# A change to a kernel

A Trainium2 kernel in raw Bass. Each change is traced through the code before it is run; then its result is given, and at the end why.

## The inputs

From the reference program:

~~~python
D_MODEL = 1024
BATCH = 1
SEQ = 256
DEPTH = 2
GRID_W = 64
A_HEADS = 4
A_DH = 64
B_HEADS = 8
B_DH = 64
NA_MAX_ROWS = 8
NA_COLS = 16
T5_BUCKETS = 32
T5_MAX_DIST = 128
Q_BLOCK = 128
C_HEADS = 4
C_DK = 128
C_DV = 256
C_GATE_RANK = 16
C_GATE_NORM = 16.0
C_CHUNK = 64
N_GROUPS = 4
EXP_PER_GROUP = 8
N_EXPERTS = N_GROUPS * EXP_PER_GROUP
TOP_K_IN_GROUP = 2
D_EXPERT = 512
EPS = 1e-6
MIX_WIDTH = A_HEADS * 2 * A_DH + B_HEADS * B_DH
EV_IN = 3 * A_HEADS * 2 * A_DH + 3 * B_HEADS * B_DH
OD_SIZES = (C_HEADS * C_DK, C_HEADS * C_DK, C_HEADS * C_DV, C_HEADS * C_DV, C_GATE_RANK, C_GATE_RANK)
OD_IN = sum(OD_SIZES)
N_EVEN = (DEPTH + 1) // 2
N_ODD = DEPTH // 2
kernel_name = "hybrid_diffattn_natten_gla_hmoe"
_drawn_inputs = setup_inputs
def setup_inputs(seed: int = 0) -> dict:
    key = jax.random.key(seed)
    ks = jax.random.split(key, 26)
    nrm = lambda k, shape, scale: jax.random.normal(k, shape, jnp.float32) * scale
    gain = lambda k, shape: 1.0 + nrm(k, shape, 0.02)
    return {
        'x': nrm(ks[0], (BATCH, SEQ, D_MODEL), 1.0),
        't5_bias': nrm(ks[1], (T5_BUCKETS, A_HEADS), 0.5),
        'norm_mix': gain(ks[2], (DEPTH, D_MODEL)),
        'norm_ffn': gain(ks[3], (DEPTH, D_MODEL)),
        'norm_final': gain(ks[4], (D_MODEL,)),
        'ev_w_in': nrm(ks[5], (N_EVEN, D_MODEL, EV_IN), D_MODEL ** -0.5),
        'ev_lambda': nrm(ks[6], (N_EVEN, 4, A_DH), 0.1),
        'ev_subln': gain(ks[7], (N_EVEN, 2 * A_DH)),
        'ev_rpb': nrm(ks[8], (N_EVEN, B_HEADS, 2 * NA_MAX_ROWS - 1, 2 * NA_COLS - 1), 0.5),
        'ev_w_out': nrm(ks[9], (N_EVEN, MIX_WIDTH, D_MODEL), MIX_WIDTH ** -0.5),
        'od_w_in': nrm(ks[10], (N_ODD, D_MODEL, OD_IN), D_MODEL ** -0.5),
        'od_w_gk_fwd': nrm(ks[11], (N_ODD, C_GATE_RANK, C_HEADS * C_DK), C_GATE_RANK ** -0.5),
        'od_b_gk_fwd': nrm(ks[12], (N_ODD, C_HEADS * C_DK), 0.1),
        'od_w_gk_bwd': nrm(ks[13], (N_ODD, C_GATE_RANK, C_HEADS * C_DK), C_GATE_RANK ** -0.5),
        'od_b_gk_bwd': nrm(ks[14], (N_ODD, C_HEADS * C_DK), 0.1),
        'od_out_norm': gain(ks[15], (N_ODD, C_DV)),
        'od_w_out': nrm(ks[16], (N_ODD, C_HEADS * C_DV, D_MODEL), (C_HEADS * C_DV) ** -0.5),
        'moe_w_grp': nrm(ks[17], (DEPTH, D_MODEL, N_GROUPS), D_MODEL ** -0.5),
        'moe_b_grp': nrm(ks[18], (DEPTH, N_GROUPS), 0.01),
        'moe_w_exp': nrm(ks[19], (DEPTH, D_MODEL, N_EXPERTS), D_MODEL ** -0.5),
        'moe_b_exp': nrm(ks[20], (DEPTH, N_EXPERTS), 0.01),
        'moe_w_gate': nrm(ks[21], (DEPTH, N_EXPERTS, D_MODEL, D_EXPERT), D_MODEL ** -0.5),
        'moe_w_up': nrm(ks[22], (DEPTH, N_EXPERTS, D_MODEL, D_EXPERT), D_MODEL ** -0.5),
        'moe_w_down': nrm(ks[23], (DEPTH, N_EXPERTS, D_EXPERT, D_MODEL), D_EXPERT ** -0.5),
    }
def setup_inputs(seed=0):
    import zlib
    import numpy as np
    out = dict(_drawn_inputs(seed))
    spreads = {}
    factors = {'norm_final': 2.869, 'od_b_gk_fwd': 2.71, 'od_out_norm': 3.193, 'moe_b_exp': 3.342}
    for name, (base, spread) in spreads.items():
        noise = np.random.default_rng([zlib.crc32(name.encode()), seed]).standard_normal(out[name].shape)
        drawn = base * np.exp(spread * noise) if base else spread * noise
        out[name] = __import__('jax').numpy.asarray(drawn.astype(out[name].dtype))
    for name, factor in factors.items():
        out[name] = (out[name] * factor).astype(out[name].dtype)
    return out
~~~

## The kernel

This version passes the check below. Parts that the changes do not touch are left out, as marked.

~~~python
from contextlib import ExitStack
import math
import concourse.bass as bass
import numpy as np
from concourse import mybir
OUTS = ["out"]
P = 128
F32 = mybir.dt.float32
I32 = mybir.dt.int32
ALU = mybir.AluOpType
ACT = mybir.ActivationFunctionType
AX_X = mybir.AxisListType.X
SEQ, D = 256, 1024
TILES = SEQ // P
KT = D // P
EPS = 1e-6
HALF = 512
# ... lines 18 to 21 left out
ROWS = SEQ // GRID_W
# ... lines 23 to 25 left out
C_HEADS, C_DK, C_DV, C_RANK, C_CHUNK = 4, 128, 256, 16, 64
# ... lines 27 to 31 left out
FT = D_EXPERT // P
QUARTER = D // 4
LAST_PARTS = ((0, 2), (2, 3), (3, 4))
KINDS = ("gate", "up", "down")
LIGHT, LIGHT_SLOTS = 3, 32
HEAVY, HEAVY_SLOTS = 2, 64
ROUND_SLOTS = LIGHT * LIGHT_SLOTS
# ... lines 39 to 41 left out
LIGHT_GROUPS = LIGHT_EXPERTS // GROUP
EARLY_GROUPS = LIGHT_GROUPS - 1
HEAVY_ROUND = 2 * EARLY_GROUPS
ROUNDS = HEAVY_ROUND + 3
LAST = ROUNDS - 1
MOE_GROUPS = LIGHT_GROUPS + 1
MAX_EXTRA = SEQ // LIGHT_SLOTS - 1
UNIT = 8 * HALF
IN_UNITS = 6
# ... lines 51 to 85 left out
def distance_rows(t5_bias):
    rel = np.arange(2 * SEQ) - (SEQ - 1)
    half, exact = T5_BUCKETS // 2, T5_BUCKETS // 4
# ... lines 89 to 93 left out
    at = P - 1 + np.arange(3 * P)[None, :] - np.arange(P)[:, None]
# ... lines 95 to 101 left out
        for rows, blocks in ((slice(0, EDGE_Q), (2 * t, 2 * t + 1)), (slice(EDGE_Q, P), (2, 1))):
# ... lines 103 to 128 left out
    for m, at in enumerate((0, 32)):
# ... lines 130 to 135 left out
def build(nc, A, out):
    ctx = ExitStack()
    with ctx:
        def sb(name, shape, dt=F32):
            return ctx.enter_context(nc.sbuf_tensor("sb_" + name, shape, dt))
        def sem(name):
            return ctx.enter_context(nc.semaphore(name))
        ctx.enter_context(nc.allow_non_contiguous_dma(reason="small strided constants"))
        x = sb("x", [P, TILES, D])
        hn = sb("hn", [P, TILES, D])
# ... lines 146 to 151 left out
        psum = ctx.enter_context(nc.psum_tensor("psum", [P, 8, HALF], F32))
        unit = [weights[:, u * UNIT:(u + 1) * UNIT] for u in range(IN_UNITS + 3)]
        SLOT = {"gate": 0, "up": 3, "down": 6}
        arena = weights[:, IN_UNITS * UNIT:]
        held = arena[:, 3 * UNIT:4 * UNIT]
        held_down = arena[:, 4 * UNIT:5 * UNIT]
        used = [0]
        def carve(n):
            used[0] += n
            assert used[0] <= ARENA, used[0]
            return arena[:, used[0] - n:used[0]]
        ident = cst[:, C_IDENT:C_IDENT + 128]
        tri = [cst[:, C_TRIF:C_TRIF + 128], cst[:, C_TRIB:C_TRIB + 128]]
        before = cst[:, C_RANKU:C_RANKU + 128]
# ... lines 166 to 178 left out
        gain = params[:, 0:4 * KT].rearrange("p (n j) -> p n j", n=4)
# ... lines 180 to 190 left out
        used[0] = 0
# ... lines 192 to 212 left out
        used[0] = 0
# ... lines 214 to 217 left out
        lg = carve(4 * HALF).rearrange("p (c n) -> p c n", c=4)
        GATE_ROW = 32
# ... lines 220 to 223 left out
        assert used[0] >= 3 * UNIT
        wgk = carve(HALF)
        wgf = carve(KT * (GATE_ROW + C_RANK)).rearrange("p (j c) -> p j c", j=KT)
        assert used[0] <= 4 * UNIT
        inv_row.append(carve(SEQ))
        att = carve(HALF)
        attm = carve(3 * SEQ).rearrange("p (b n) -> p b n", b=3)
        ktok = carve(2 * HALF).rearrange("p (b t m n) -> p b t m n", b=2, t=2, m=2)
        state = carve(2 * 2 * 3 * C_DV).rearrange("p (b m c n) -> p b m c n", b=2, m=2, c=3)
        o1 = hn
        lastg = tiny(2 * C_HEADS * 4).rearrange("p (m h c) -> p m h c", m=2, h=C_HEADS)
# ... lines 235 to 243 stand in the diff
        rt_b = carve(TILES * 32).rearrange("p (t c) -> p t c", t=TILES)
        rt_oh = carve(TILES * 4).rearrange("p (t c) -> p t c", t=TILES)
        rt_sel = carve(TILES * 8).rearrange("p (t c) -> p t c", t=TILES)
        rt_o1 = carve(TILES * 8).rearrange("p (t c) -> p t c", t=TILES)
        rt_o2 = carve(TILES * 8).rearrange("p (t c) -> p t c", t=TILES)
# ... lines 249 to 258 left out
        rt_from = carve(3 * LIGHT_EXPERTS).rearrange("p (k e) -> p k e", k=3)
        rt_c = carve(20)
        gfin = held[:, 0:D]
        y = hn
        in_full = [sem(f"in_full{c}") for c in range(IN_UNITS)]
        out_full = sem("out_full")
# ... lines 265 to 270 stand in the diff
        third_psum, third_done, third_scat, third_added = (
            sem("third_psum"), sem("third_done"), sem("third_scat"), sem("third_added"))
        x_loaded = [sem(f"x_loaded{t}") for t in range(TILES)]
        ident_loaded = sem("ident_loaded")
        cst_loaded = sem("cst_loaded")
# ... lines 276 to 296 left out
        proj_psum = sem("proj_psum")
# ... lines 298 to 322 left out
        class PassSems:
            def __init__(self, name, started, apart, held):
                self.started = started
                self.apart = apart
                self.held = held
                self.full = {kind: sem(f"{name}_{kind}_full") for kind in KINDS}
                self.used = {kind: sem(f"{name}_{kind}_used") for kind in KINDS}
                self.sel_done = sem(name + "_sel_done")
                self.gselT_psum = sem(name + "_gselT_psum")
# ... lines 332 to 337 stand in the diff
                self.hidT_done = sem(name + "_hidT_done")
                self.y0_psum = sem(name + "_y0_psum")
                self.y0_done = sem(name + "_y0_done")
                self.y1_done = sem(name + "_y1_done")
                self.scat_psum = sem(name + "_scat_psum")
                self.x_added = sem(name + "_x_added")
        main = PassSems("main", 0, {"gate": 1, "up": LIGHT, "down": 1 + LIGHT}, {"gate": 1, "up": 0, "down": 1})
        more = PassSems("more", 1, {"gate": 0, "up": 0, "down": 0}, {"gate": 0, "up": 0, "down": 0})
        past_if = sem("past_if")
# ... lines 347 to 354 stand in the diff
        def x_blocks(t, r):
            if (t, r) == (1, 0):
                return hid.rearrange("p (j t) -> p j t", j=4)
            return hT[:, 4 * r:4 * r + 4, t * P:(t + 1) * P]
        PROJ_UNITS = 12
        PAIR_BANKS = (2, 3, 0, 1)
        def head_A(h, t):
            at = (2 * (h % 2) + t) * P
            return psum[:, 6 + h // 2, at:at + P]
        MAIN_COLS = (slice(0, EDGE), slice(GRID_W - EDGE, GRID_W))
        MID_COLS = (slice(EDGE, EDGE + MIDDLE), slice(EDGE + MIDDLE, EDGE + 2 * MIDDLE))
# ... lines 366 to 371 left out
        OUT_HEADS = (slice(0, 2), slice(2, 3), slice(3, 4))
# ... lines 373 to 380 left out
        def _(sp):
            arena_free = ((o_psum, 8 + B_PAIRS), (o1T_done, 4))
            def mixer_weights(layer):
                for c in range(IN_UNITS):
                    if layer == 1:
                        sp.wait_ge(main.used[KINDS[c // 3]], ROUNDS)
                    at = 0
                    if layer == 0 and c == 0:
                        for b in range(2):
                            sp.dma_start(unit[c][:, at:at + D], w_ins[layer][c][:, at:at + D]
                                         ).then_inc(first_full[b], 16)
                            at += D
                    sp.dma_start(unit[c][:, at:UNIT], w_ins[layer][c][:, at:UNIT]).then_inc(in_full[c], 16)
                    if layer == 0 and c == 2:
                        sp.dma_start(lamrow, A["ev_lambda"].rearrange("l a d -> l (a d)").partition_broadcast(P)
                                     ).then_inc(tables_loaded, 16)
                        sp.dma_start(spread.rearrange("p t n -> p (t n)"), A["token_spread"]).then_inc(tables_loaded, 16)
                        sp.dma_start(biasA.rearrange("p h c -> p (h c)"),
                                     A["distance_rows"].rearrange("p h c -> p (h c)")).then_inc(tables_loaded, 16)
                if layer == 0:
# ... lines 401 to 409 stand in the diff
                    at = m * GATE_ROW
                    sp.dma_start(wgk[at:at + C_RANK, :], A[w][0]).then_inc(gates_loaded, 16)
                    sp.dma_start(wgk[at + C_RANK:at + C_RANK + 1, :], A[b]).then_inc(gates_loaded, 16)
            def final_gain():
                sp.dma_start(gfin, A["norm_final"].rearrange("(a n) -> a n", a=1).partition_broadcast(P)
                             ).then_inc(gfin_loaded, 16)
            def known(layer, kind, e, dst, done_sem):
# ... lines 417 to 438 stand in the diff
                        sp.wait_ge(quarter_used, 3 * layer + part + 1)
                    else:
                        sp.wait_ge(main.used["gate"], layer * ROUNDS + 1)
                    rows = slice(part * 2 * HALF, (part + 1) * 2 * HALF)
                    for k in range(1, LIGHT):
                        src = A["moe_w_gate"][layer, LIGHT + k].rearrange("(p j) n -> p (j n)", p=P)
                        sp.dma_start(unit[SLOT["gate"] + k][:, rows], src[:, rows]
                                     ).then_inc(main.full["gate"] if part == 3 else held_full, 16)
# ... lines 447 to 456 stand in the diff
            def later_round(layer, s, n, r, columns=False):
                if r == HEAVY_ROUND:
                    es = [expert_at(LIGHT_EXPERTS + k) for k in range(HEAVY)]
                else:
                    place = (r if r < HEAVY_ROUND else r - 1) * LIGHT
                    es = [expert_at(place + k) for k in range(LIGHT)]
                for kind in KINDS:
                    sp.wait_ge(s.used[kind], n)
                    w = A["moe_w_" + kind][layer]
                    if columns and kind == "up":
                        for half in range(2):
                            at = slice(half * 4 * HALF, (half + 1) * 4 * HALF)
                            for k, e in enumerate(es):
                                src = w[bass.ds(e, 1)].rearrange("e (p j) n -> p (e j n)", p=P)
                                sp.dma_start(unit[SLOT[kind] + k][:, at], src[:, at]).then_inc(last_up[half], 16)
                        continue
                    if columns and kind == "down":
                        for i, (first, end) in enumerate(LAST_PARTS):
                            at = slice(first * FT * QUARTER, end * FT * QUARTER)
                            for k, e in enumerate(es):
                                src = w[bass.ds(e, 1)].rearrange("e p n -> p (e n)")
                                sp.dma_start(unit[SLOT[kind] + k][:, at], src[:, at]).then_inc(last_full[i], 16)
                        continue
                    for k, e in enumerate(es):
                        rows = "e p n -> p (e n)" if kind == "down" else "e (p j) n -> p (e j n)"
                        src = w[bass.ds(e, 1)].rearrange(rows, **({} if kind == "down" else {"p": P}))
                        sp.dma_start(unit[SLOT[kind] + k], src).then_inc(s.full[kind], 16)
            for t in range(TILES):
                sp.dma_start(x[:, t], A["x"][0, t * P:(t + 1) * P, :]).then_inc(x_loaded[t], 16)
            for layer in range(2):
# ... lines 487 to 495 left out
                with sp.If(extra > 0):
                    for kind in KINDS:
                        sp.wait_ge(main.used[kind], layer * ROUNDS + HEAVY_ROUND + 1)
# ... lines 499 to 502 left out
                    for kind in KINDS:
                        sp.wait_ge(more.used[kind], (past + extra) * ROUNDS + 1)
# ... lines 505 to 514 left out
        def _(gp):
# ... lines 516 to 522 left out
            for t in range(TILES):
# ... lines 524 to 527 left out
                gp.tensor_copy(Vmid[rows], V0[rows, t, HALF:D]).then_inc(mid_done, 1)
        @block.scalar
        def _(act):
            act.dma_start(ident, A["ident"]).then_inc(ident_loaded, 16)
            act.dma_start(params, A["parameters"]).then_inc(params_loaded, 16)
            act.wait_ge(gp_done, 1)
            def square_sums(n):
                nc.scalar.activation(warm2, warm, ACT.Sqrt).then_inc(act_chain, 1)
                for k, (t, half) in enumerate(halves_in(n)):
# ... lines 537 to 541 left out
                    else:
                        act.wait_ge(main.x_added, 4 * ROUNDS * (n // 2) + (k + 1))
                    cols = slice(half * HALF, (half + 1) * HALF)
                    at = 4 * n + 2 * t + half
# ... lines 546 to 561 left out
            def mixer0():
# ... lines 563 to 577 left out
                def probs_B(v):
# ... lines 579 to 583 left out
                    for g in range(4):
                        at = 16 + 4 * v + g
                        nc.scalar.activation(pr[:, v % 2, g * P:(g + 1) * P], sc[:, v % 2, g * P:(g + 1) * P],
                                             ACT.Exp, bias=negmax[:, at:at + 1],
                                             accum_out=rowsum[:, at:at + 1]).then_inc(pr_done, 1)
# ... lines 589 to 621 left out
            def mixer1():
# ... lines 623 to 651 left out
                for h in range(C_HEADS):
                    half, t = h // 2, h % 2
                    act.wait_ge(proj_psum, 2 * IN_UNITS + 9 + h)
# ... lines 655 to 671 left out
            def expert_round(s, n, group=None, rows=ROUND_SLOTS, first=False):
                act.wait_ge(s.used["gate"], n + (1 + s.started))
                nc.scalar.activation(hid[0:rows], psum[0:rows, 0], ACT.Silu).then_inc(s.silu_done, 1)
# ... lines 675 to 679 left out
                nc.scalar.activation(ysel[0:rows, 0:HALF], psum[0:rows, 2], ACT.Copy).then_inc(s.y0_done, 1)
# ... lines 681 to 713 left out
        def _(dve):
# ... lines 715 to 723 left out
            def inverse(n, t):
                i = TILES * n + t
                first = 4 * n + 2 * t
                at = [halves_in(n).index((t, half)) for half in range(2)]
                dve.wait_ge(sumsq_done, 4 * n + at[0] + 1)
                chained(nc.vector.tensor_scalar(ms_part[:, i:i + 1], sumsq[:, first:first + 1], 1.0 / D, EPS,
                                                ALU.mult, ALU.add))
                dve.wait_ge(sumsq_done, 4 * n + at[1] + 1)
# ... lines 732 to 762 left out
            def mixer0():
                def projected(i):
                    dve.wait_ge(proj_psum, i + 1)
                    c, half = i // 2, i % 2
                    bank = psum[:, i % 2]
# ... lines 768 to 771 left out
                    elif c == 4:
                        raw = bank.rearrange("p (k r i h w) -> p k h r i w", k=2, r=ROWS, i=2, h=2)
                        inv = inv_row[0].rearrange("p (r i h w) -> p h r i w", r=ROWS, i=2, h=2)
                        for k in range(2):
                            dst = qkT[:, 12 + 2 * half + k, :].rearrange("p (h i r w) -> p h r i w", h=2, i=2, r=ROWS)
# ... lines 777 to 779 left out
                    elif c == 3:
                        raw = bank.rearrange("p (b r w) -> p b r w", b=2, r=ROWS)
                        inv = inv_row_q.rearrange("p (r w) -> p r w", r=ROWS)
                        for at, cols in QUERY_PARTS:
                            n = ROWS * (cols.stop - cols.start)
                            dst = qkT[:, 8 + 2 * half:10 + 2 * half, at:at + n].rearrange("p b (r w) -> p b r w", r=ROWS)
# ... lines 786 to 850 left out
                def placed_B(v):
                    dve.wait_ge(o_psum, 8 + v + 1)
                    o = psum[:, PAIR_BANKS[v], 0:SEQ].rearrange("p (t q) -> p t q", t=TILES)
                    dst = mixT[:, 4 + v].rearrange("p (r w) -> p r w", r=ROWS)
# ... lines 855 to 916 left out
            def mixer1():
# ... lines 918 to 926 left out
                def projected(i):
                    dve.wait_ge(proj_psum, 2 * IN_UNITS + i + 1)
                    bank = psum[:, i % 2]
                    if i < 4:
                        dst = (qT, kT)[i // 2][:, 2 * (i % 2):2 * (i % 2) + 2, :]
# ... lines 932 to 952 left out
                for m, last in ((0, C_CHUNK - 1), (1, 0)):
                    src = ep[:, :, m, :].rearrange("p h (c i) -> p h c i", i=C_CHUNK)[:, :, :, last]
                    dst = lastg[:, m]
# ... lines 956 to 974 left out
                def states(h, step):
                    dve.wait_ge(u_psum, 3 * h + step + 1)
                    for m in range(2):
# ... lines 978 to 980 left out
                        dst = state[:, h % 2, m, step]
                        if step == 0:
                            nc.vector.tensor_scalar(dst, u, e, None, ALU.mult).then_inc(u_read, 1)
# ... lines 984 to 987 left out
                    if step:
                        for m in range(2):
                            c = step if m == 0 else 3 - step
                            dst = state[:, h % 2, m, step]
# ... lines 992 to 1039 left out
            def route(layer):
# ... lines 1041 to 1061 left out
                chained(V.tensor_tensor(ex[:, :, 0:4], logit[:, :, 0:4], gmax.to_broadcast([P, 2, 4]), ALU.subtract))
                tmp = rt_b.rearrange("p t (e g) -> p t e g", g=4)
                chained(V.tensor_tensor(tmp, logit[:, :, 4:36].rearrange("p t (g e) -> p t e g", g=4),
                                        rt_oh.unsqueeze(2).to_broadcast([P, 2, 8, 4]), ALU.mult))
# ... lines 1066 to 1072 left out
                oh4 = rt_oh.unsqueeze(3).to_broadcast([P, 2, 4, 8])
                M4 = rt_M.rearrange("p t (g e) -> p t g e", g=4)
                G4 = rt_G.rearrange("p t (g e) -> p t g e", g=4)
                V.tensor_tensor(M4, oh4, rt_a[:, :, 0:8].unsqueeze(2).to_broadcast([P, 2, 4, 8]), ALU.mult
                                ).then_inc(mask_done, 1)
                R = rt_R
                dve.wait_ge(mask_done, layer + 1)
                chained(V.tensor_scalar(R, rt_M, -FAR, FAR, ALU.mult, ALU.add))
# ... lines 1081 to 1087 stand in the diff
                chained(V.tensor_scalar(w2, ex[:, :, 4:5], 1.0, None, ALU.add))
                chained(V.tensor_tensor(w2, w2, gsum, ALU.mult))
                chained(V.reciprocal(w1, w2))
                chained(V.tensor_tensor(w2, w1, ex[:, :, 4:5], ALU.mult))
                chained(V.tensor_tensor(rt_o1, rt_o1, w1.to_broadcast([P, 2, 8]), ALU.mult))
                chained(V.tensor_tensor(rt_o2, rt_o2, w2.to_broadcast([P, 2, 8]), ALU.mult))
                chained(V.tensor_tensor(rt_o1, rt_o1, rt_o2, ALU.add))
                chained(V.tensor_tensor(G4, oh4, rt_o1.unsqueeze(2).to_broadcast([P, 2, 4, 8]), ALU.mult))
                put_in_order(layer)
            def put_in_order(layer):
# ... lines 1098 to 1102 left out
                late = slice(GROUP, EXPERTS)
# ... lines 1104 to 1156 left out
            heavy_sel = sel[:, :, 0:P].rearrange("p t (e s) -> p t e s", e=HEAVY)
            light_iota = iota[:, 0:LIGHT_SLOTS].unsqueeze(1).unsqueeze(1).to_broadcast([P, TILES, GROUP, LIGHT_SLOTS])
            heavy_iota = iota.unsqueeze(1).unsqueeze(1).to_broadcast([P, TILES, HEAVY, HEAVY_SLOTS])
            def plain_one_hot(s, ranks, g):
                nc.vector.tensor_tensor(light_sel, light_iota, light_shape(ranks, g), ALU.is_equal
                                        ).then_inc(s.sel_done, 1)
            def plain_heavy(s, ranks):
                nc.vector.tensor_tensor(heavy_sel, heavy_iota, heavy_shape(ranks), ALU.is_equal
                                        ).then_inc(s.sel_done, 1)
            def weighted_one_hot(s, gn, g):
                dve.wait_ge(s.gath_psum, gn * 4 + 4)
                nc.vector.tensor_tensor(light_sel, light_sel, light_shape(rt_G, g), ALU.mult).then_inc(s.sel_done, 1)
            def weighted_heavy(s, gn):
                dve.wait_ge(s.gath_psum, gn * 4 + 4)
                nc.vector.tensor_tensor(heavy_sel, heavy_sel, heavy_shape(rt_G), ALU.mult).then_inc(s.sel_done, 1)
            def gathered(layer, s, gn, slots=GROUP_SLOTS):
                for b in range(4):
                    dve.wait_ge(s.gath_psum, gn * 4 + (b + 1))
                    nc.vector.tensor_tensor(
                        hsel[:, 2 * b:2 * b + 2, 0:slots],
# ... lines 1177 to 1182 stand in the diff
                    nc.vector.tensor_tensor(
                        hsel[:, 4 * b:4 * b + 4, h * ROUND_SLOTS:(h + 1) * ROUND_SLOTS],
                        psum[:, GATHER_BANKS[2 * h + b], 0:4 * ROUND_SLOTS].rearrange("p (j s) -> p j s", j=4),
                        gain[:, 2 * layer + 1, 4 * b:4 * b + 4].unsqueeze(2).to_broadcast([P, 4, ROUND_SLOTS]),
                        ALU.mult).then_inc(s.hsel_done, 1)
            def gated_hidden(s, n, rows=ROUND_SLOTS):
                dve.wait_ge(s.silu_done, n + 1)
                dve.wait_ge(s.used["up"], n + (1 + s.started))
                nc.vector.tensor_tensor(hid[0:rows], hid[0:rows], psum[0:rows, 1], ALU.mult).then_inc(s.hid_done, 1)
            def second_half(s, n, rows=ROUND_SLOTS):
                dve.wait_ge(s.used["down"], n + (1 + s.started))
                nc.vector.tensor_copy(ysel[0:rows, HALF:D], psum[0:rows, 3]).then_inc(s.y1_done, 1)
            def add_round(s, n, quarters=range(4)):
                for i in quarters:
                    half, t = i // 2, i % 2
                    dve.wait_ge(s.scat_psum, n * 4 + (i + 1))
                    xs = x[:, t, half * HALF:(half + 1) * HALF]
                    nc.vector.tensor_tensor(xs, xs, psum[:, SCATTER_BANKS[i]], ALU.add).then_inc(s.x_added, 1)
# ... lines 1201 to 1222 left out
            def early_rounds(layer, s, ranks, k):
                def group(g, alone=False, before_heavy=False):
# ... lines 1225 to 1230 left out
                    else:
                        light_rounds(s, (ranks, g + 1), r, gn, following="light", alone=alone,
                                     first=layer if alone else None)
# ... lines 1234 to 1245 left out
            def final_rounds(layer, s, ranks, k):
# ... lines 1247 to 1258 left out
                dve.wait_ge(s.used["down"], r + 2)
# ... lines 1260 to 1263 left out
            dve.sem_inc(main.x_added, 4)
            dve.sem_inc(more.x_added, 4)
            dve.wait_ge(params_loaded, 16)
            gains(0)
            for layer in range(2):
# ... lines 1269 to 1271 left out
                early_rounds(layer, main, rt_R, layer)
                extra, past = further(dve, layer)
                dve.wait_ge(main.x_added, 4 * (layer * ROUNDS + HEAVY_ROUND + 1) + 4)
                with dve.If(extra > 0):
                    with dve.Fori(0, extra) as it:
                        rest = rt_new[:, 0:TILES]
                        for cols, slots in ((slice(0, LIGHT_EXPERTS), LIGHT_SLOTS),
                                            (slice(LIGHT_EXPERTS, EXPERTS), HEAVY_SLOTS)):
                            nc.vector.tensor_scalar(rest[:, :, cols], rest[:, :, cols], -float(slots), None, ALU.add
                                                    ).then_inc(shifted, 1)
                        dve.wait_ge(shifted, (past + it) * 2 + 2)
# ... lines 1283 to 1289 stand in the diff
                    dve.sem_inc(past_if, 1)
                final_rounds(layer, main, rt_R, layer)
                if layer == 0:
                    gains(1)
            dve.wait_ge(gfin_loaded, 16)
# ... lines 1295 to 1298 left out
        def _(pe):
            def mm(o, l, r, start, stop):
                return nc.tensor.matmul(o, l, r, start=start, stop=stop, skip_group_check=True)
            def turn_h(layer, halves):
                for t, r in halves:
# ... lines 1304 to 1306 left out
                    else:
                        pe.wait_ge(main.x_added, 4 * ROUNDS + 2 * r + t + 1)
# ... lines 1309 to 1338 left out
            def column_tokens(j, i):
                if j == 0:
                    pe.wait_ge(hTc_done, KT)
                return hTc[:, j, i * P:(i + 1) * P]
            def project(layer, c, i, group, step, by_token, free=None):
                if c == layer == i == 0:
                    pe.wait_ge(first_full[step], 16)
                elif i == step == 0 or (c == layer == step == 0):
# ... lines 1347 to 1349 left out
                if by_token:
                    w = unit[c].rearrange("p (j n) -> p j n", j=KT)
                    for j in range(4 * step, 4 * step + 4):
                        ins = mm(psum[:, group % 2], by_token(j, i), w[:, j, :], j == 0, j == KT - 1)
                else:
                    w = unit[c].rearrange("p (b j n) -> p b j n", b=4, j=KT)
                    for j in range(KT):
                        ins = mm(psum[:, group % 2, step * SEQ:(step + 1) * SEQ], w[:, 2 * i + step, j], hT[:, j, :],
                                 j == 0, j == KT - 1)
                if step == 1:
# ... lines 1360 to 1366 stand in the diff
                        if i == 0 and at == hook_at:
                            hook()
                        if i == 3 and at == 0:
                            turn_x(layer, 0, 0)
                            turn_x(layer, 0, 1)
                        if i == 3 and at == 4:
# ... lines 1373 to 1376 left out
                        if i == 0 and at in turned:
                            pe.wait_ge(*turned[at])
                        ins = mm(psum[:, 4 + i], mixT[:, b, t * P:(t + 1) * P],
                                 w[b // 4][:, b % 4, half * HALF:(half + 1) * HALF], at == 0, at == 7)
                    ins.then_inc(out_psum, 1)
            def mixer0():
# ... lines 1383 to 1413 left out
                def turn(u):
# ... lines 1415 to 1417 left out
                    src = dif[:, u % 2] if u < 8 else pr[:, u % 2]
# ... lines 1419 to 1479 left out
            def mixer1():
# ... lines 1481 to 1489 left out
                def gates(c):
                    t, m = c // 2, c % 2
                    rows = slice(m * GATE_ROW, m * GATE_ROW + C_RANK + 1)
                    mm(psum[:, 2 + c], gT[rows, t * P:(t + 1) * P], wgk[rows, :], True, True).then_inc(lx_psum, 1)
# ... lines 1494 to 1582 left out
            def route(layer):
# ... lines 1584 to 1590 left out
                mm(psum[:, 3, 0:64], before, rt_M.rearrange("p t e -> p (t e)"), True, False)
                mm(psum[:, 3, 32:64], ones, rt_M[:, 0, :], False, True).then_inc(rank_psum, 1)
                mm(psum[:, 2, 64:96], ones, rt_M[:, 0, :], True, False)
                mm(psum[:, 2, 64:96], ones, rt_M[:, 1, :], False, True).then_inc(rank_psum, 1)
            def gather(s, gn, after, slots=GROUP_SLOTS):
                pe.wait_ge(s.sel_done, gn * 2 + 1)
                for b in range(4):
                    if b == 1 or b == 2:
                        pe.wait_ge(s.x_added, after * 4 + (b + 2))
                    elif b == 3:
                        pe.wait_ge(s.hsel_done, gn * 4 + 1)
                    for jj in range(2):
                        j = 2 * b + jj
                        for t in range(TILES):
# ... lines 1605 to 1610 stand in the diff
                    bank = GATHER_BANKS[2 * h + b]
                    if bank in SCATTER_BANKS:
                        pe.wait_ge(s.x_added, after * 4 + (3 + SCATTER_BANKS.index(bank)))
                    if h and b:
                        pe.wait_ge(s.hsel_done, gn * 4 + 1)
                    for jj in range(4):
                        j = 4 * b + jj
                        for t in range(TILES):
                            ins = mm(psum[:, bank, jj * ROUND_SLOTS:(jj + 1) * ROUND_SLOTS],
                                     hn[:, t, j * P:(j + 1) * P], sel[:, t, h * ROUND_SLOTS:(h + 1) * ROUND_SLOTS],
                                     t == 0, t == TILES - 1)
                    ins.then_inc(s.gath_psum, 1)
            def turn_gates(s, gn, rows):
                pe.wait_ge(s.sel_done, gn * 2 + 2)
                for h in range(2 if rows == ROUND_SLOTS else 1):
                    for t in range(TILES):
                        ins = nc.tensor.transpose(psum[0:rows, 7, (2 * h + t) * P:(2 * h + t + 1) * P],
                                                  sel[:, t, h * rows:(h + 1) * rows], ident)
                ins.then_inc(s.gselT_psum, 1)
            def scatter(s, n, h, half, rows=ROUND_SLOTS):
                pe.wait_ge((s.y0_done, s.y1_done)[half], n + 1)
                for t in range(TILES):
                    i = 2 * half + t
                    pe.wait_ge(s.x_added, n * 4 + (i + 3))
                    mm(psum[:, SCATTER_BANKS[i]], gselT[0:rows, h, t * P:(t + 1) * P],
                       ysel[0:rows, half * HALF:(half + 1) * HALF], True, True).then_inc(s.scat_psum, 1)
            def last_columns(s, k, n, h, us):
                def multiply(i, done_sem):
                    first, end = LAST_PARTS[i]
                    pe.wait_ge(last_full[i], 16 * LIGHT * (k + 1))
                    ws = [down_columns(u, first, end - first) for u in us]
                    for f in range(FT):
                        for e in range(LIGHT):
                            at = f * ROUND_SLOTS + e * LIGHT_SLOTS
# ... lines 1645 to 1647 left out
                    ins.then_inc(done_sem, 1)
                def scatter_quarter(q, banks, t, done_sem):
                    mm(psum[:, banks[t], 0:QUARTER], gselT[0:ROUND_SLOTS, h, t * P:(t + 1) * P],
                       ysel[0:ROUND_SLOTS, q * QUARTER:(q + 1) * QUARTER], True, True).then_inc(done_sem, 1)
# ... lines 1652 to 1656 left out
                for t in range(TILES):
                    pe.wait_ge(s.x_added, n * 4 + (t + 5))
# ... lines 1659 to 1664 left out
            def expert_round(s, k, r, gn, h, heavy=False, holds=False, first=False, frees=False, prior=True, turn=False, ahead=None,
                             columns=False):
                n = k * ROUNDS + r
                experts, slots = (HEAVY, HEAVY_SLOTS) if heavy else (LIGHT, LIGHT_SLOTS)
                rows = experts * slots
                after_heavy = not heavy and isinstance(r, int) and r > HEAVY_ROUND
                def arrived(kind):
                    apart = s.apart[kind]
                    loads = k * (EXPERTS - apart) + (r * LIGHT + experts)
                    if after_heavy:
                        loads = loads - (LIGHT - HEAVY)
                    if not first:
                        loads = loads - s.held[kind]
                    pe.wait_ge(s.full[kind], loads * 16)
                def expand(kind, bank):
                    ws = [unit[SLOT[kind] + e].rearrange("p (j n) -> p j n", j=KT) for e in range(experts)]
                    if kind == "gate" and holds:
                        pe.wait_ge(held_full, 16 * (1 + 3 * (LIGHT - 1)) * (k + 1))
                        ws[0] = held.rearrange("p (j n) -> p j n", j=KT)
                    if kind == "up" and holds:
                        pe.wait_ge(up_half_full, 16 * LIGHT * (k + 1))
# ... lines 1686 to 1695 stand in the diff
                        elif kind == "gate" and h and j == 0:
# ... lines 1697 to 1703 stand in the diff
                        if kind == "up" and frees and j == KT // 2 - 1:
                            ins.then_inc(up_half_used, 1)
                    ins.then_inc(s.used[kind], 1)
                expand("gate", 0)
                if prior:
                    scatter(s, n - 1, 1 - h, 0)
                    scatter(s, n - 1, 1 - h, 1)
                if turn and not first:
                    turn_gates(s, gn, rows)
                expand("up", 1)
                pe.wait_ge(s.hid_done, n + 1)
                for f in range(FT):
                    ins = nc.tensor.transpose(psum[:, 4, f * rows:(f + 1) * rows],
                                              hid[0:rows].rearrange("p (c f) -> p f c", f=FT)[:, f, :],
                                              ident[0:rows, 0:rows])
                ins.then_inc(s.hidT_psum, 1)
                if first:
                    gather_round(s, gn, n, 1)
# ... lines 1722 to 1732 left out
                else:
                    for half in range(2):
                        ws = [down_columns(u, 2 * half, 2) for u in us]
                        for f in range(FT):
                            for e in range(experts):
                                at = f * rows + e * slots
                                ins = mm(psum[slots * e:slots * (e + 1), 2 + half].rearrange("p (q n) -> p q n", q=2),
                                         hidT[:, at:at + slots], ws[e][:, f], f == 0, f == FT - 1)
                        ins.then_inc((s.y0_psum, s.used["down"])[half], 1)
                if columns and k == 0:
                    turn_h(1, halves_in(2)[2:4])
                if first:
                    turn_gates(s, gn, rows)
                if turn:
                    pe.wait_ge(s.gselT_done, gn + 1)
            def early_rounds(s, k, held_gate=False):
                def group(g, first=False, last=False):
# ... lines 1750 to 1756 stand in the diff
                group(EARLY_GROUPS - 1, last=True)
                expert_round(s, k, HEAVY_ROUND, k * MOE_GROUPS + EARLY_GROUPS, 0, heavy=True, turn=True)
                for half in range(2):
                    scatter(s, k * ROUNDS + HEAVY_ROUND, 0, half, P)
            def final_rounds(s, k, columns=False):
                gn = k * MOE_GROUPS + EARLY_GROUPS + 1
                gather(s, gn, k * ROUNDS + HEAVY_ROUND + 1)
                expert_round(s, k, HEAVY_ROUND + 1, gn, 0, prior=False, turn=True)
                expert_round(s, k, LAST, gn, 1, columns=columns)
                if not columns:
                    for half in range(2):
                        scatter(s, k * ROUNDS + LAST, 1, half)
            for kind in KINDS:
                pe.sem_inc(more.used[kind], 1)
            pe.wait_ge(ident_loaded, 16)
            for layer in range(2):
# ... lines 1773 to 1781 left out
                with pe.If(extra > 0):
                    pe.wait_ge(main.x_added, 4 * (layer * ROUNDS + HEAVY_ROUND + 1) + 4)
# ... lines 1784 to 1786 left out
                    pe.wait_ge(more.x_added, (past + extra) * (4 * ROUNDS) + 4)
# ... lines 1788 to 1791 left out
def kernel(**inputs):
# ... lines 1793 to 1811 left out
    A = {n: nc.dram_tensor(n, a.shape, F32, kind="ExternalInput").ap() for n, a in arrays.items()}
# ... lines 1813 to 1816 left out
~~~

## The check

Each version is built for the chip and then run in the instruction-level simulator with its race detector on. The run must end, and the outputs must be finite and agree with the reference within bounds. A version can fail by a data race, a semaphore race, a deadlock, NaN or inf, wrong values, a read of memory that it has not written, or a refusal by the build. The simulator fills memory that was never written with NaN and refuses most reads of bytes that still belong to an earlier tile.

## Change 1, to the kernel above

~~~diff
--- before.py
+++ after.py
@@ -235,9 +235,10 @@
         used[0] = 5 * UNIT
         hsel = hT
         sel = carve(TILES * GROUP_SLOTS).rearrange("p (t s) -> p t s", t=TILES)
+        hid = carve(HALF)
+        up_rows = arena[:, used[0]:used[0] + UNIT // 2]
         gselT = carve(2 * SEQ).rearrange("p (h t) -> p h t", h=2)
         ysel = carve(D)
-        hid = carve(HALF)
         hidT = carve(HALF)
         rt_logit = carve(TILES * 36).rearrange("p (t c) -> p t c", t=TILES)
         rt_a = carve(TILES * 32).rearrange("p (t c) -> p t c", t=TILES)
@@ -265,6 +266,7 @@
         held_full = sem("held_full")
         held_down_full = sem("held_down_full")
         quarter_used, up_half_used, up_half_full = sem("quarter_used"), sem("up_half_used"), sem("up_half_full")
+        up_rows_full = sem("up_rows_full")
         first_full = [sem(f"first_full{b}") for b in range(2)]
         last_full = [sem(f"last_full{i}") for i in range(len(LAST_PARTS))]
         last_up = [sem(f"last_up{h}") for h in range(2)]
@@ -332,6 +334,8 @@
                 self.gselT_done = sem(name + "_gselT_done")
                 self.gath_psum = sem(name + "_gath_psum")
                 self.hsel_done = sem(name + "_hsel_done")
+                self.early_gath = sem(name + "_early_gath")
+                self.early_hsel = sem(name + "_early_hsel")
                 self.silu_done = sem(name + "_silu_done")
                 self.hid_done = sem(name + "_hid_done")
                 self.hidT_psum = sem(name + "_hidT_psum")
@@ -347,8 +351,10 @@
         shifted = sem("shifted")
         SCATTER_BANKS = (5, 6, 5, 6)
         GATHER_BANKS = (7, 5, 6, 7)
+        PAIR_GATHER_BANKS = (7, 5, 6, 4)
         w_ins = [A["ev_w_in_units"], A["od_w_in_units"]]
         w_outs = [A["ev_w_out_units"], A["od_w_out_units"]]
+        OUT_UNITS = (3, 4)
         TURN_ORDER = [[(0, 0), (0, 1), (1, 0), (1, 1)], [(0, 0), (1, 0), (0, 1), (1, 1)]]
         def halves_in(n):
             return TURN_ORDER[0] if n % 2 else TURN_ORDER[min(n, 1)]
@@ -401,9 +407,12 @@
                     sp.dma_start(wr.rearrange("p l b c -> p (l b c)"), A["router"]).then_inc(cst_loaded, 16)
                     sp.dma_start(cst[:, P:C_END], A["cst"]).then_inc(cst_loaded, 16)
                     sp.dma_start(biasB.rearrange("p v n -> p (v n)"), A["window_bias"]).then_inc(biasB_loaded, 16)
-                for h in range(2):
-                    sp.wait_ge(proj_psum, 2 * IN_UNITS * layer + 2 * h + 2)
-                    sp.dma_start(unit[h], w_outs[layer][h]).then_inc(out_full, 16)
+                for c in range(LIGHT):
+                    sp.wait_ge(proj_psum, 2 * IN_UNITS * layer + 2 * c + 2)
+                    known(layer, "gate", c, unit[SLOT["gate"] + c], main.full["gate"])
+                for h, c in enumerate(OUT_UNITS):
+                    sp.wait_ge(proj_psum, 2 * IN_UNITS * layer + 2 * c + 2)
+                    sp.dma_start(unit[c], w_outs[layer][h]).then_inc(out_full, 16)
             def gate_weights():
                 sp.dma_start(wgf.rearrange("p j c -> p (j c)"), A["od_low_rank"]).then_inc(gates_loaded, 16)
                 for m, (w, b) in enumerate((("od_w_gk_fwd", "od_b_gk_fwd"), ("od_w_gk_bwd", "od_b_gk_bwd"))):
@@ -417,22 +426,24 @@
                 w = A["moe_w_" + kind][layer, e]
                 src = w if kind == "down" else w.rearrange("(p j) n -> p (j n)", p=P)
                 sp.dma_start(dst, src).then_inc(done_sem, 16)
+            def half_rows(layer, kind, e, half, dst, done_sem):
+                src = A["moe_w_" + kind][layer, e].rearrange("(p j) n -> p (j n)", p=P)
+                sp.dma_start(dst, src[:, half * (UNIT // 2):(half + 1) * (UNIT // 2)]).then_inc(done_sem, 16)
             def expert_at(place):
                 return sp.value_load(order[0:1, place:place + 1], min_val=0, max_val=EXPERTS - 1)
             def first_round(layer):
-                sp.wait_ge(proj_psum, 2 * IN_UNITS * layer + 6)
-                known(layer, "gate", 2, unit[SLOT["gate"] + 2], main.full["gate"])
-                for k in range(LIGHT):
-                    sp.wait_ge(proj_psum, 2 * IN_UNITS * layer + 8 + 2 * k)
-                    known(layer, "up", k, unit[SLOT["up"] + k], main.full["up"])
+                sp.wait_ge(proj_psum, 2 * IN_UNITS * layer + 12)
+                known(layer, "up", 2, unit[SLOT["up"] + 2], main.full["up"])
                 sp.wait_ge(*arena_free[layer])
                 for k in range(LIGHT):
                     known(layer, "down", k, unit[SLOT["down"] + k], main.full["down"])
                 known(layer, "gate", LIGHT, held, held_full)
                 known(layer, "down", LIGHT, held_down, held_down_full)
+                half_rows(layer, "up", 0, 0, up_rows, up_rows_full)
                 sp.wait_ge(out_psum, 4 * layer + 4)
-                for k in range(2):
-                    known(layer, "gate", k, unit[SLOT["gate"] + k], main.full["gate"])
+                half_rows(layer, "up", 0, 1, unit[SLOT["up"]][:, UNIT // 2:UNIT], main.full["up"])
+                known(layer, "up", 1, unit[SLOT["up"] + 1], main.full["up"])
+                half_rows(layer, "up", LIGHT, 0, unit[SLOT["up"]][:, 0:UNIT // 2], up_half_full)
             def second_round(layer):
                 for part in range(4):
                     if part < 3:
@@ -447,10 +458,9 @@
                 for half, (done_sem, count, full) in enumerate(((up_half_used, layer + 1, up_half_full),
                                                                 (main.used["up"], layer * ROUNDS + 1, main.full["up"]))):
                     sp.wait_ge(done_sem, count)
-                    rows = slice(half * 4 * HALF, (half + 1) * 4 * HALF)
-                    for k in range(LIGHT):
-                        src = A["moe_w_up"][layer, LIGHT + k].rearrange("(p j) n -> p (j n)", p=P)
-                        sp.dma_start(unit[SLOT["up"] + k][:, rows], src[:, rows]).then_inc(full, 16)
+                    for k in range(0 if half else 1, LIGHT):
+                        half_rows(layer, "up", LIGHT + k, half,
+                                  unit[SLOT["up"] + k][:, half * (UNIT // 2):(half + 1) * (UNIT // 2)], full)
                 sp.wait_ge(main.used["down"], layer * ROUNDS + 1)
                 for k in range(1, LIGHT):
                     known(layer, "down", LIGHT + k, unit[SLOT["down"] + k], main.full["down"])
@@ -1081,7 +1091,7 @@
                 dve.wait_ge(rank_psum, 2 * layer + 1)
                 chained(V.tensor_tensor(R, R, psum[:, 3, 0:64].rearrange("p (t e) -> p t e", t=2), ALU.add))
                 plain_one_hot(main, rt_R, 0)
-                gathered_round(layer, main, layer * MOE_GROUPS, 0)
+                gathered_pairs(layer, main, layer * MOE_GROUPS, layer)
                 dve.wait_ge(exp_route, layer + 1)
                 gsum, w1, w2 = rt_s[:, :, 3:4], rt_s[:, :, 4:5], rt_s[:, :, 5:6]
                 chained(V.tensor_reduce(gsum, ex[:, :, 0:4], AX_X, ALU.add))
@@ -1177,6 +1187,18 @@
                         psum[:, GATHER_BANKS[b], 0:2 * slots].rearrange("p (j s) -> p j s", j=2),
                         gain[:, 2 * layer + 1, 2 * b:2 * b + 2].unsqueeze(2).to_broadcast([P, 2, slots]),
                         ALU.mult).then_inc(s.hsel_done, 1)
+            def gathered_pairs(layer, s, gn, k):
+                for b in range(4):
+                    if b % 2:
+                        dve.wait_ge(s.gath_psum, gn * 4 + (b // 2 + 1))
+                    else:
+                        dve.wait_ge(s.early_gath, k * 2 + (b // 2 + 1))
+                    nc.vector.tensor_tensor(
+                        hsel[:, 2 * b:2 * b + 2, 0:ROUND_SLOTS],
+                        psum[:, PAIR_GATHER_BANKS[b], 0:2 * ROUND_SLOTS].rearrange(
+                            "p (j s) -> p j s", j=2),
+                        gain[:, 2 * layer + 1, 2 * b:2 * b + 2].unsqueeze(2).to_broadcast([P, 2, ROUND_SLOTS]),
+                        ALU.mult).then_inc(s.hsel_done if b % 2 else s.early_hsel, 1)
             def gathered_round(layer, s, gn, h):
                 for b in range(2):
                     dve.wait_ge(s.gath_psum, gn * 4 + (2 * h + b + 1))
@@ -1283,7 +1305,7 @@
                         dve.sem_inc(past_if, 1)
                         k = past + it
                         plain_one_hot(more, rest, 0)
-                        gathered_round(layer, more, k * MOE_GROUPS, 0)
+                        gathered_pairs(layer, more, k * MOE_GROUPS, k)
                         early_rounds(layer, more, rest, k)
                         final_rounds(layer, more, rest, k)
                     dve.wait_ge(more.x_added, (past + extra) * (4 * ROUNDS) + 4)
@@ -1360,7 +1382,7 @@
                     ins.then_inc(proj_psum, 1)
             def project_out(layer, blocks, turned, hook_at, hook):
                 pe.wait_ge(out_full, 32 * (layer + 1))
-                w = [unit[h].rearrange("p (b n) -> p b n", b=4) for h in range(2)]
+                w = [unit[c].rearrange("p (b n) -> p b n", b=4) for c in OUT_UNITS]
                 for i in range(4):
                     t, half = i // 2, i % 2
                     for at, b in enumerate(blocks):
@@ -1605,6 +1627,17 @@
                             ins = mm(psum[:, GATHER_BANKS[b], jj * slots:(jj + 1) * slots],
                                      hn[:, t, j * P:(j + 1) * P], sel[:, t, 0:slots], t == 0, t == TILES - 1)
                     ins.then_inc(s.gath_psum, 1)
+            def gather_pair(s, gn, after, b):
+                if b == 0:
+                    pe.wait_ge(s.sel_done, gn * 2 + 1)
+                bank = PAIR_GATHER_BANKS[b]
+                if bank in SCATTER_BANKS:
+                    pe.wait_ge(s.x_added, after * 4 + (3 + SCATTER_BANKS.index(bank)))
+                for j in (2 * b, 2 * b + 1):
+                    for t in range(TILES):
+                        ins = mm(psum[:, bank, (j % 2) * ROUND_SLOTS:(j % 2 + 1) * ROUND_SLOTS],
+                                 hn[:, t, j * P:(j + 1) * P], sel[:, t, 0:ROUND_SLOTS], t == 0, t == TILES - 1)
+                ins.then_inc(s.gath_psum if b % 2 else s.early_gath, 1)
             def gather_round(s, gn, after, h):
                 pe.wait_ge(s.sel_done, gn * 2 + 1)
                 for b in range(2):
@@ -1686,10 +1719,17 @@
                     by_rows = columns and kind == "up"
                     if not by_rows:
                         arrived(kind)
+                    first_rows = up_rows.rearrange("p (j n) -> p j n", j=KT // 2)
+                    if kind == "up" and frees:
+                        pe.wait_ge(up_rows_full, 16 * (k + 1))
                     for j in range(KT):
                         if by_rows and j % 4 == 0:
                             pe.wait_ge(last_up[j // 4], 16 * LIGHT * (k + 1))
+                        if kind == "gate" and first and j in (2, 4):
+                            gather_pair(s, gn, k * ROUNDS, j // 2 + 1)
                         if kind == "gate" and first and j % 4 == 0:
+                            pe.wait_ge(s.early_hsel, k * 2 + (j // 4 + 1))
+                        elif kind == "gate" and first and j % 4 == 2:
                             pe.wait_ge(s.hsel_done, gn * 4 + (j // 4 + 1))
                         elif kind == "gate" and h == 0 and not first and j % 2 == 0:
                             pe.wait_ge(s.hsel_done, gn * 4 + (j // 2 + 1))
@@ -1697,7 +1737,8 @@
                             pe.wait_ge(s.hsel_done, gn * 4 + 4)
                         for e in range(experts):
                             at = h * rows + e * slots
-                            ins = mm(psum[slots * e:slots * (e + 1), bank], hsel[:, j, at:at + slots], ws[e][:, j, :],
+                            w = first_rows if kind == "up" and frees and e == 0 and j < KT // 2 else ws[e]
+                            ins = mm(psum[slots * e:slots * (e + 1), bank], hsel[:, j, at:at + slots], w[:, j, :],
                                      j == 0, j == KT - 1)
                         if kind == "gate" and frees and j % 2 and j < KT - 1:
                             ins.then_inc(quarter_used, 1)
@@ -1750,7 +1791,8 @@
                     gn = k * MOE_GROUPS + g
                     expert_round(s, k, g * 2, gn, 0, first=first, frees=first and held_gate, prior=not first, turn=True)
                     expert_round(s, k, g * 2 + 1, gn, 1, ahead=P if last else GROUP_SLOTS, holds=first and held_gate)
-                gather_round(s, k * MOE_GROUPS, k * ROUNDS, 0)
+                for b in range(2):
+                    gather_pair(s, k * MOE_GROUPS, k * ROUNDS, b)
                 group(0, first=True)
                 with pe.Fori(1, EARLY_GROUPS - 1) as g:
                     group(g)
~~~

### Trace

1. The diff in order.
 - Carve: `hid` moves ahead of `gselT`; `up_rows` names the 2048 columns that follow it without carving them.
 - Semaphores: `up_rows_full`, and per pass `early_gath` and `early_hsel`. Constants: `PAIR_GATHER_BANKS = (7, 5, 6, 4)`, `OUT_UNITS = (3, 4)`.
 - SP, `mixer_weights`: the first three gate experts go to units 0 to 2; the output weights go to units 3 and 4.
 - SP, `first_round`: up 2 into unit 5, half of up 0 into `up_rows`, its other half and up 1 after `out_psum`, and half of up expert 3 into unit 3.
 - SP, `second_round`: the first-half loop skips k = 0.
 - DVE: `gathered_pairs` replaces `gathered_round(..., 0)` twice.
 - PE: `project_out` units, `gather_pair`, its calls before `group(0)` and inside the gate loop, new `hsel` waits, and `first_rows` as an up operand.

2. Space: `sel` takes 2*192 = 384 columns if a group is two rounds of 96, then `hid` 512. `UNIT // 2` is 8*512/2 = 2048. The carves that follow are `gselT` 512, `ysel` 1024 and `hidT` 512, 2048 in all. So `up_rows` covers exactly those three, and `rt_logit` starts right after it, where it stood before. No total grows.

3. Can `up_rows` be overwritten before its last read? The read is in the frees round's up expansion, e = 0, j = 0 to 3. `hidT` is filled after `hidT_psum`, whose transposes PE issues after `expand("up", 1)`. `ysel` comes after the down products. `gselT` needs `turn_gates`, which the first round calls at its end (`if turn and not first` skips the early one). PE matmuls complete in program order by the Trainium skill's page on TensorE, so each writer's semaphore follows the reads.

4. Can the `up_rows` DMA hit older readers? It sits behind `sp.wait_ge(*arena_free[layer])`, as do `held` and `held_down`. In layer 1, layer 0's scatters (reading `gselT` and `ysel`) precede projection on PE, and SP has waited on layer 1's `proj_psum`. The mixer1 carves after the `4 * UNIT` assert are 256+512+768+1024+3072 = 5632, so `state` may reach at most 1536 columns past 5*UNIT. It shares its last readers with the part under `held_down`, ahead of `o1T_done` 4. Whether a mixer0 buffer or a scratch output lies in that stretch is in omitted lines; nothing printed puts one there.

5. Does `hid` at columns 384 to 896 meet live data? `x_blocks(1, 0)` uses it for turned x, whose source is tile 1's output projection, i = 2, finished after all of `mixT` was turned at i = 0. Mixer1's `state` is dead by then. The mixer0 layout is omitted again.

6. Gate loads: unit c is rewritten after `proj_psum` 24*layer/2 + 2c + 2. The coefficient is actually `2 * IN_UNITS * layer`, 12 per layer: values 2, 4, 6 in layer 0 and 14, 16, 18 in layer 1. The old code freed units at the same counts. `main.full["gate"]` gets 3*16 = 48 before round 0, as `arrived` needs, and the next increment waits for `main.used["gate"]`. The count holds.

7. Output weights: unit 3 after 8, unit 4 after 10 (20 and 22 in layer 1). Both add 16, so `out_full` is 32*(layer+1), and `project_out` reads `OUT_UNITS`. SP now blocks until group 10 where it blocked until group 4. Could something PE needs earlier be queued behind? `first_round` carries only expert weights. The call site of `gate_weights` is omitted; the printed lines show no cycle.

8. Up loads, layer 0: up 2 at `proj_psum` 12, then after `out_psum` 4 the second half of up 0 and all of up 1. That is 48 on `main.full["up"]`, matching loads = 0 + 3. Units 3 and 4 are rewritten only after `out_psum` shows all four output groups done. `up_rows_full` gets 16 per layer against `16 * (k + 1)`. For e = 0, rows j 0 to 3 come from `up_rows` viewed as 4 by 512, and 4 to 7 from the second half of unit 3. The source `(p j) n` half 0 is those j.

9. Is expert 3's early half safe in unit 3? Round 0 never reads that half, by the `w = first_rows` choice. `up_half_full` gets 1 early plus 2 in `second_round`: 48, as waited. Half 1 runs k = 0 to 2 after `main.used["up"]`; round 1 needs 6*16 = 96, being 48 + 48. Layer 1 adds the 29 loads per layer that `EXPERTS - 3` gives. In the more pass `held_gate` is False, so `frees` is False and `up_rows` is never read.

10. Pair counts, k = 0, gn = 0. PE issues b = 0 (`early_gath` 1) and b = 1 (`gath_psum` 1). At gate j = 0 it waits `early_hsel` 1; at j = 2 it issues b = 2, then waits `hsel_done` 1; at j = 4 it issues b = 3, then waits `early_hsel` 2; at j = 6 `hsel_done` 2. DVE takes b in order 0, 1, 2, 3 with waits 1, 1, 2, 2. Does DVE block PE? Its b = 2 needs only the j = 2 gather, which follows b = 0. No cycle. `gathered_round(h=1)` then waits `gath_psum` 3 and 4, still right. For k = 1 the base is 2 on the early pair and `MOE_GROUPS` * 4 on the others.

11. Banks. Bank 5 waits `x_added` 4*after+3 and bank 6 waits 4*after+4, the last quarters of the round before; the initial `sem_inc` of 4 fits. Bank 7's earlier gate transposes were evacuated before `gselT_done`. Bank 4: its last users are the hidden transposes, copied out before `hidT_done`, which the down product needs; at layer start, output quarter i = 0, added to x before routing made `sel`. Afterwards PE waits `hsel_done` 2 at j = 6, so DVE has read bank 4 before transposes refill it. `gather_round(..., 1)` refills 6 and 7 after all four pair reads. The open gate groups sit in bank 0, so a start in another bank clears none of their bits, by the Trainium skill's PSUM page.

12. `sel` is multiplied by the gates only after `gath_psum` gn*4+4, later than b = 3. `hsel` writes are 2 by 96 columns of a 192-column bank read, legal on VectorE. Five semaphores are added; the total is not printed.

13. Every printed count and overlay closes. The riskiest new access is the DMA into `up_rows` over `gselT`, `ysel` and `hidT`, closed by `arena_free` before it and `pe.wait_ge(up_rows_full, 16 * (k + 1))` after. The remaining doubt is the omitted mixer0 layout, which would show as a data race. A pass is expected.

Verdict before the run: it passes the check (chance of passing: 80 in 100).

### Result

The version passed the check. It also gave the right result on a Trainium2 chip.

## Why change 1 passed

A near version failed with a data race:

~~~text
PsumBankConflict: PSUM bank conflict (core 0): DVE READ(psum) and the earlier PE WRITE(psum) both use PSUM bank 7, partitions 0-31, and nothing orders them: the earlier instruction is PE instruction #387 and engine DVE is only synchronized with PE instructions through #383.
Prior Instruction I-5847 :  PE Matmult out=[dt.float32@psum_set+3872:[[4096, 128], [1, 96]]] in=[dt.float32@sb_weights_set+45248:[[49152, 128], [1, 96]], dt.float32@sb_hn_set+1408:[[2048, 128], [1, 128]]] start_tensor_calc=False stop_tensor_calc=True tile_size=(128, 128) tile_position=(0, 0)  update:S[main_gath_psum]++1
[cut]
~~~

From that version to this one:

~~~diff
--- before.py
+++ after.py
@@ -352,4 +352,5 @@
         SCATTER_BANKS = (5, 6, 5, 6)
         GATHER_BANKS = (7, 5, 6, 7)
+        PAIR_GATHER_BANKS = (7, 5, 6, 4)
         w_ins = [A["ev_w_in_units"], A["od_w_in_units"]]
         w_outs = [A["ev_w_out_units"], A["od_w_out_units"]]
@@ -1195,5 +1196,5 @@
                     nc.vector.tensor_tensor(
                         hsel[:, 2 * b:2 * b + 2, 0:ROUND_SLOTS],
-                        psum[:, GATHER_BANKS[b // 2], (b % 2) * 2 * ROUND_SLOTS:(b % 2 + 1) * 2 * ROUND_SLOTS].rearrange(
+                        psum[:, PAIR_GATHER_BANKS[b], 0:2 * ROUND_SLOTS].rearrange(
                             "p (j s) -> p j s", j=2),
                         gain[:, 2 * layer + 1, 2 * b:2 * b + 2].unsqueeze(2).to_broadcast([P, 2, ROUND_SLOTS]),
@@ -1630,10 +1631,10 @@
                 if b == 0:
                     pe.wait_ge(s.sel_done, gn * 2 + 1)
-                bank = GATHER_BANKS[b // 2]
-                if b % 2 == 0 and bank in SCATTER_BANKS:
+                bank = PAIR_GATHER_BANKS[b]
+                if bank in SCATTER_BANKS:
                     pe.wait_ge(s.x_added, after * 4 + (3 + SCATTER_BANKS.index(bank)))
                 for j in (2 * b, 2 * b + 1):
                     for t in range(TILES):
-                        ins = mm(psum[:, bank, (j % 4) * ROUND_SLOTS:(j % 4 + 1) * ROUND_SLOTS],
+                        ins = mm(psum[:, bank, (j % 2) * ROUND_SLOTS:(j % 2 + 1) * ROUND_SLOTS],
                                  hn[:, t, j * P:(j + 1) * P], sel[:, t, 0:ROUND_SLOTS], t == 0, t == TILES - 1)
                 ins.then_inc(s.gath_psum if b % 2 else s.early_gath, 1)
~~~

The gather is now handed over in pairs, so VectorE reads pair b while TensorE already writes pair b + 1. It holds because each pair has its own bank: `PAIR_GATHER_BANKS = (7, 5, 6, 4)`, used on both sides as `psum[:, bank, ...]` and `psum[:, PAIR_GATHER_BANKS[b], ...]`.

The near version used `GATHER_BANKS[b // 2]`, putting pairs 0 and 1 in bank 7 and pairs 2 and 3 in bank 5. Its message fits pair 1. Offset 3872 - 7*512 = 288 = 3*96, and the `hn` offset 1408 = 1024 + 3*128, so the write is j = 3, t = 1, which increments `main_gath_psum`. VectorE was synchronized only through #383, four matmuls before #387: the end of pair 0, signalled by `early_gath`. The reader is thus likely pair 0's read in `gathered_pairs`. Disjoint columns do not help; the message and the Trainium skill's PSUM page both judge by bank and quadrant.

With separate banks, each must also be free before TensorE writes it; `gather_pair` itself waits only for 5 and 6. `if bank in SCATTER_BANKS` now tests every pair, covering 5 and 6. Bank 4 is refilled by the hidden transposes only after the gate's j = 6 wait on `hsel_done` 2, which pair 3's read gives.

The trace in hindsight. The forecast was right. Steps 10 and 11 decided it: the recounted waits (`early_gath` 1, `gath_psum` 1, `early_gath` 2, `gath_psum` 2) and the bank reuse in 5, 6, 7 and 4 agree with the code.

What is missing is the overlap that broke the near version: no step asks whether VectorE's read of pair 0 meets TensorE's write of pair 1. Step 13 ranks the `up_rows` DMA as riskiest instead.

Steps 4, 5 and 7 rest on left-out mixer layout and call sites, step 9's `held_gate` in the more pass on a left-out call, and step 11's remarks on the earlier users of banks 7 and 4 on left-out evacuations. The result settles these, the semaphore total in step 12, and the cycle doubt in step 7, for this run; `held_gate` in the more pass it settles only if that pass was executed.

To carry over. When a PSUM hand-over is split into smaller signalled pieces, check that the piece being read and the pieces the producer may already be writing lie in different banks, since disjoint columns of one bank and quadrant still conflict.
